# A change to a kernel

A Trainium2 kernel in raw Bass. Each change is traced through the code before it is run; then its result is given, and at the end why.

## The inputs

From the reference program:

~~~python
D_MODEL = 1024
BATCH = 1
SEQ = 256
DEPTH = 2
ATT_HEADS = 4
D_ATT = D_MODEL // 2
ATT_DV = D_ATT // ATT_HEADS
ATT_DK = ATT_DV // 2
CC_CH = D_MODEL // 4
CC_GROUPS = 4
CC_K = 31
SC_CH = D_MODEL // 4
SC_K = 3
D_MIX = D_ATT + CC_CH + SC_CH
Q_COLS = ATT_HEADS * 2 * ATT_DK
K_COLS = ATT_HEADS * 2 * ATT_DK
V_COLS = ATT_HEADS * ATT_DV
CC_COLS = 2 * CC_CH
SC_COLS = 3 * SC_CH
D_IN = Q_COLS + K_COLS + V_COLS + CC_COLS + SC_COLS
D_FF = ((8 * D_MODEL // 3 + 255) // 256) * 256
MEM_LEN = 256
XA_HEADS = 4
XA_HD = D_MODEL // XA_HEADS
Q_BLOCK = 128
EPS = 1e-6
kernel_name = "hymba_style_diffattn_conformer_shortconv_hybrid"
_drawn_inputs = setup_inputs
def setup_inputs(seed: int = 0) -> dict:
    key = jax.random.key(seed)
    ks = iter(jax.random.split(key, 40))
    def nrm(shape, scale):
        return jax.random.normal(next(ks), shape, jnp.float32) * scale
    def gain(shape):
        return 1.0 + nrm(shape, 0.02)
    L, D, F = DEPTH, D_MODEL, D_FF
    return {
        "x": nrm((BATCH, SEQ, D), 1.0),
        "mem": nrm((BATCH, MEM_LEN, D), 1.0),
        "ffn1_norm": gain((L, D)),
        "ffn1_w_gate": nrm((L, D, F), D ** -0.5),
        "ffn1_w_up": nrm((L, D, F), D ** -0.5),
        "ffn1_w_down": nrm((L, F, D), F ** -0.5),
        "mix_norm": gain((L, D)),
        "w_in": nrm((L, D, D_IN), D ** -0.5),
        "lam_q1": nrm((L, ATT_DK), 0.1),
        "lam_k1": nrm((L, ATT_DK), 0.1),
        "lam_q2": nrm((L, ATT_DK), 0.1),
        "lam_k2": nrm((L, ATT_DK), 0.1),
        "diff_subln": gain((L, ATT_DV)),
        "cc_dw": nrm((L, CC_K, CC_CH), CC_K ** -0.5),
        "cc_dw_b": nrm((L, CC_CH), 0.01),
        "cc_ln_g": gain((L, CC_CH)),
        "cc_ln_b": nrm((L, CC_CH), 0.01),
        "sc_dw": nrm((L, SC_K, SC_CH), SC_K ** -0.5),
        "w_out": nrm((L, D_MIX, D), D_MIX ** -0.5),
        "xa_norm": gain((L, D)),
        "mem_norm": gain((L, D)),
        "xa_wq": nrm((L, D, XA_HEADS * XA_HD), D ** -0.5),
        "xa_wkv": nrm((L, D, 2 * XA_HEADS * XA_HD), D ** -0.5),
        "xa_wo": nrm((L, XA_HEADS * XA_HD, D), D ** -0.5),
        "ffn2_norm": gain((L, D)),
        "ffn2_w_gate": nrm((L, D, F), D ** -0.5),
        "ffn2_w_up": nrm((L, D, F), D ** -0.5),
        "ffn2_w_down": nrm((L, F, D), F ** -0.5),
        "final_norm": gain((D,)),
    }
def setup_inputs(seed=0):
    import zlib
    import numpy as np
    out = dict(_drawn_inputs(seed))
    spreads = {}
    factors = {'ffn1_norm': 3.739,
     'lam_q1': 3.103,
     'lam_k2': 2.801,
     'diff_subln': 4.854,
     'cc_dw_b': 7.347,
     'cc_ln_g': 6.607,
     'cc_ln_b': 8.0,
     'xa_norm': 8.0,
     'mem_norm': 8.0,
     'ffn2_norm': 6.05,
     'final_norm': 2.745}
    for name, (base, spread) in spreads.items():
        noise = np.random.default_rng([zlib.crc32(name.encode()), seed]).standard_normal(out[name].shape)
        drawn = base * np.exp(spread * noise) if base else spread * noise
        out[name] = __import__('jax').numpy.asarray(drawn.astype(out[name].dtype))
    for name, factor in factors.items():
        out[name] = (out[name] * factor).astype(out[name].dtype)
    return out
~~~

## The kernel

This version passes the check below. Parts that the changes do not touch are left out, as marked.

~~~python
from contextlib import ExitStack
import concourse.bass as bass
from concourse import mybir
F32 = mybir.dt.float32
F32R = mybir.dt.float32r
BF16 = mybir.dt.bfloat16
ALU = mybir.AluOpType
ACT = mybir.ActivationFunctionType
AX_X = mybir.AxisListType.X
P = 128
EPS = 1e-6
NORMS = ("ffn1_norm", "mix_norm", "xa_norm", "ffn2_norm", "mem_norm")
D, T, L, F = 1024, 256, 2, 2816
HEADS, DK, DV = 4, 64, 128
CC, KC, KS = 256, 31, 3
XH, XD = 4, 256
KD = D // P
TT = T // P
N = 512
# ... lines 20 to 48 left out
        for ks, c in head_order(4 * l + 3 * f):
# ... lines 50 to 64 left out
RING_BLOCKS = [((l,) + name, width) for l in range(L) for name, width in layer_blocks(l)]
INDEX = {name: i for i, (name, width) in enumerate(RING_BLOCKS)}
def ring_places():
    place, before, at = [], [], 0
    for i, (_, w) in enumerate(RING_BLOCKS):
        at = 0 if at + w > RING else at
# ... lines 71 to 77 left out
SHIFT = 16
# ... lines 79 to 122 left out
K_ID = 0
# ... lines 124 to 129 left out
        self.sem, self.order, self.n, self.next = sem, {e: i for i, e in enumerate(events)}, len(events), 0
        assert len(self.order) == self.n
    def one(self, event):
        assert self.order[event] == self.next % self.n, event
        self.next += 1
        return 1
    def at(self, layer, event):
        return layer * self.n + self.order[event] + 1
def hymba_kernel(nc, x_d, mem_d, memT_d, w_d, par_d, const_d, fin_d, out_d):
    ctx = ExitStack()
    with ctx:
        def sb(name, shape, dt=F32):
            return ctx.enter_context(nc.sbuf_tensor(name, shape, dt))
        def sem(name):
            return ctx.enter_context(nc.semaphore(name))
# ... lines 145 to 148 left out
        def signals(name, events):
            return Signals(sem(name), events)
# ... lines 151 to 161 left out
        m, hq = halves(0), halves(SHIFT)
# ... lines 163 to 165 left out
        ident = const[:, K_ID:K_ID + P]
# ... lines 167 to 173 left out
        eps = sb("eps", [P, 8])
        ssq = sb("ssq", [P, 2, TT])
        var = sb("var", [P, TT])
        mean_sq = sb("mean_sq", [P, TT])
        ones = sb("ones", [P, 2])
        rinv = sb("rinv", [P, TT])
# ... lines 180 to 182 left out
        xs = sb("xs", [P, TT])
# ... lines 184 to 188 left out
        qk_hi = sb("qk_hi", [P, 2 * HEADS, T], F32R)
        hq_hi, hq_lo = hq[:, :, 0, :], hq[:, :, 1, :]
# ... lines 191 to 197 left out
        rinv_bc = scratch[:, 7 * T:8 * T]
        rinv_sq = scratch[:, 6 * T:7 * T]
        v_sb = sb("v_sb", [P, TT, N])
        u_sb = sb("u_sb", [P, TT, CC])
        gbc, sums = overlay(("gbc", [P, TT, N], F32), ("sums", [P, TT, N], F32R))
        gch = sb("gch", [P, TT, CC])
        sig = sb("sig", [P, TT, CC])
        u_pad = sb("u_pad", [P, 2, KC - 1 + T])
        s_pad = sb("s_pad", [P, 2, KS - 1 + T])
        gbT = sb("gbT", [P, 2, T])
        on_sb = sb("on_sb", [P, TT, HEADS, DV])
        acc = sb("acc", [P, 2, T])
        acc2 = sb("acc2", [P, 2, T])
        halves_sum = acc2
        rms = sb("rms", [P, TT])
        root = sb("root", [P, TT])
# ... lines 214 to 217 left out
        accs = sb("accs", [P, 2, T])
        sq = sig
        std = sb("std", [P, T])
        s_sb = gbc
# ... lines 222 to 228 stand in the diff
        probT = sb("probT", [P, 4, P])
        k_sb = on_sb[:, :, :, :].rearrange("p t h d -> p (t h d)").rearrange("p (h t) -> p h t", h=HEADS)
# ... lines 231 to 240 left out
        rmem_bc = sb("rmem_bc", [P, T])
        rden = sb("rden", [P, HEADS])
        lam2 = sb("lam2", [P, 2])
        elam = sb("elam", [P, 2])
# ... lines 245 to 250 left out
        G = [GG[:, i, :] for i in range(4)]
        DD = ctx.enter_context(nc.psum_tensor("D", [P, 4, N], F32))
        DB = [DD[:, i, :] for i in range(4)]
# ... lines 254 to 267 left out
        s_blk = sem("block_multiplied")
# ... lines 269 to 272 left out
        s_mrbc = sem("rmem_broadcast")
# ... lines 274 to 278 left out
        s_ssq = sem("ssq_ready")
        s_first = sem("first_tile_squares_ready")
        s_rinv = sem("rinv_ready")
        s_diag = sem("diag_ready")
        s_bc = sem("rinv_in_psum")
        s_rbc = sem("rinv_broadcast")
        s_tail = sem("tail_copied")
# ... lines 286 to 292 stand in the diff
        s_silu = sem("silu_ready")
# ... lines 294 to 301 left out
        s_gained = sem("x_times_final_gain")
# ... lines 303 to 320 stand in the diff
        SLOPES = [2.0 ** (-8.0 * (h + 1) / HEADS) for h in range(HEADS)]
# ... lines 322 to 345 left out
        def summed(l, f, c):
            stages = [(j // 2, j % 2) for j in range(2 * l + f + 1)]
# ... lines 348 to 357 stand in the diff
            return (2, 3) if twos(l, f, c) else (gu_bank(l, f, c),)
# ... lines 359 to 365 left out
        def tok(t):
# ... lines 367 to 373 stand in the diff
        def x_columns(p):
# ... lines 375 to 385 left out
        U, GATE, GB, GC, HS = G[0], G[1], G[2], G[3], DB[0]
        SELF_K = (G[0], G[1])
        def twice(row):
            return row.rearrange("p (b t) -> p b t", b=1).to_broadcast([P, 2, T])
# ... lines 390 to 395 stand in the diff
        S_BANKS = (DD[:, 0:2, :], GG[:, 0:2, :], GG[:, 2:4, :])
        Q_BANKS = (DB[1], DB[2])
# ... lines 398 to 477 left out
        def _(pool):
            def rsqrt(out, mean_sq, v, n):
                nc.gpsimd.tensor_tensor(v, mean_sq, eps[:, 0:n], ALU.add)
                pool.drain()
                return nc.gpsimd.tensor_tensor(out, v, half[:, 0:n], ALU.pow)
            nc.gpsimd.memset(ident, 1.0)
            pool.drain()
            nc.gpsimd.affine_select(ident, ident, [[-1, P]], ALU.is_equal, 0.0, base=0, channel_multiplier=1
# ... lines 486 to 492 stand in the diff
            nc.gpsimd.memset(u_pad[:, :, :], 0.0)
# ... lines 494 to 516 stand in the diff
                    last = nc.gpsimd.tensor_tensor(qslopes[:, t, :], slopes[:, :], rms[:, t:t + 1].to_broadcast([P, HEADS]),
                                                   ALU.mult)
                last.then_inc(att_pool.sem, att_pool.one("bias"))
                for t in range(TT):
                    squares = (att_act, att_dve)[t]
                    pool.wait_ge(squares.sem, squares.at(l, f"sso{t}"))
                    nc.gpsimd.tensor_tensor(varo[:, t, :], sso[:, t, :], over_dv[:, 0:HEADS], ALU.mult)
# ... lines 524 to 530 stand in the diff
            def split_block(i):
                if BEFORE[i]:
                    act.wait_ge(s_blk, BEFORE[i])
                act.wait_ge(w_in[i % LOADS], landed(i))
                A(w_hi[:, part_hi(i)], w_raw[:, part(i)], ACT.Copy).then_inc(s_hi, 1)
            def split(l, stage, n):
                split_block(INDEX[l, stage, n] if stage[:3] == "ffn" else INDEX[l, stage, 0] + n)
            def first_hi_part(ks):
                for k in ks:
# ... lines 540 to 542 left out
                    A(a_hi[:, k, :], first_x(k), ACT.Copy, scale=gain(NORMS[0], k)).then_inc(s_ahi, 1)
            def norm_start(q):
                def high(j):
                    act.wait_ge(s_xup, 4 * (q - 1) + j + 1)
                    for k in (2 * j, 2 * j + 1):
# ... lines 548 to 554 stand in the diff
                high(2)
                squares(1)
# ... lines 557 to 565 stand in the diff
                    A(x[:, j::4, :], pair(DB[j]), ACT.Copy).then_inc(s_xcopy, 1)
            def first_norm():
                parts = head_parts(0)
                def part_of(p, c):
                    split(0, "ffn1", ("gu", c) + parts[p])
                def second_tile_squares(n):
                    act.drain()
                    for p in ((0, 1, 2), (3, 4))[n]:
                        act.wait_ge(s_x[p], x_landed(p))
                    return A(junk[:, 0:N], x_rows[:, 1, n * N:(n + 1) * N], ACT.Square, scale=D ** -0.5,
                             accum_out=ssq[:, n, 1:2])
                first_hi_part(range(1))
                part_of(0, 1)
                part_of(1, 0)
                first_hi_part(range(1, 2))
                part_of(1, 1)
                part_of(2, 0)
                first_hi_part(range(2, 4))
                part_of(2, 1)
                part_of(3, 0)
                part_of(3, 1)
                first_hi_part(range(*parts[4]))
                second_tile_squares(0)
                part_of(4, 0)
                first_hi_part(range(*parts[5]))
                part_of(5, 0)
                part_of(4, 1)
                second_tile_squares(1).then_inc(s_ssq, 1)
                part_of(5, 1)
                split(0, "ffn1", ("gu", 2, 0, 2))
# ... lines 596 to 602 stand in the diff
            def copy_tail(l, f, c):
                act.wait_ge(s_blk, gu_end(l, f, c))
                A(tail[:, :, :], GG[:, two_banks(l, f, c), T:], ACT.Copy).then_inc(s_tail, 1)
            def silu(l, f, c):
                act.wait_ge(s_gu, chunk(l, f, c))
                A(sg[:, :], gu[:, 0, :], ACT.Silu).then_inc(s_silu, 1)
# ... lines 609 to 619 stand in the diff
                act.wait_ge(s_par, 16 * l + 16)
                A(m_hi[:, k, :], m_raw[:, k, :], ACT.Copy, scale=gain("mem_norm", k)).then_inc(s_mhi, 1)
            def memory_squares(t):
                act.drain()
# ... lines 624 to 627 left out
            def ffn(l, f):
                stage = f"ffn{f + 1}"
                if (l, f) == (0, 0):
                    first_norm()
                else:
# ... lines 633 to 639 stand in the diff
                        act.wait_ge(s_sum, summed(l, f, 0))
# ... lines 641 to 667 left out
            def mixer(l):
                def q_hi(ch):
                    act.wait_ge(s_blk, INDEX[l, "in", 0] + 8 + ch)
                    A(qk_hi[:, 2 * ch:2 * ch + 2, :], pair(Q_BANKS[ch]), ACT.Copy
# ... lines 672 to 685 stand in the diff
                split(l, "in", 7)
# ... lines 687 to 690 left out
                last.then_inc(conv_act.sem, conv_act.one("sc0"))
                split(l, "in", 9)
                q_hi(0)
# ... lines 694 to 699 stand in the diff
                for g, (t, h0, n) in enumerate(GROUPS):
                    W = P * (t + 1)
                    for i in range(n):
# ... lines 703 to 716 stand in the diff
                    last = A(v_sb[:, t, :], G[2 + t][:, :], ACT.Copy, scale=rinv[:, t:t + 1])
                last.then_inc(att_act.sem, att_act.one("v"))
                act.wait_ge(att_dve.sem, att_dve.at(l, "lam2"))
                A(elam[:, :], lam2[:, :], ACT.Exp).then_inc(att_act.sem, att_act.one("elam"))
# ... lines 721 to 766 left out
                last.then_inc(att_act.sem, att_act.one("sso0"))
# ... lines 768 to 771 left out
                act.wait_ge(conv_dve.sem, conv_dve.at(l, "acc"))
                A(a_hi[:, A_ATT, :], halves_sum[:, 0, :], ACT.Copy).then_inc(conv_act.sem, conv_act.one("acchi"))
# ... lines 774 to 777 left out
                last.then_inc(att_act.sem, att_act.one("on0"))
                split(l, "kv", 7)
                act.wait_ge(conv_dve.sem, conv_dve.at(l, "sc"))
                A(a_hi[:, A_SC:A_SC + 2, :], accs[:, :, :], ACT.Copy).then_inc(conv_act.sem, conv_act.one("schi"))
                act.wait_ge(conv_dve.sem, conv_dve.at(l, "sq"))
                A(a_hi[:, A_ATT + 2, :], halves_sum[:, 1, :], ACT.Copy).then_inc(conv_act.sem, conv_act.one("sqhi"))
# ... lines 784 to 786 left out
                act.wait_ge(conv_pe.sem, conv_pe.at(l, "var"))
                A(std[:, :], VAR[:, 0:T], ACT.Sqrt, bias=eps[:, 0:1]).then_inc(conv_act.sem, conv_act.one("std"))
                split(l, "out", 1)
                o_copy(1)
                act.wait_ge(conv_dve.sem, conv_dve.at(l, "norm"))
# ... lines 792 to 794 left out
                A(a_hi[:, A_CC:A_CC + 2, :], sq[:, :, :], ACT.Copy).then_inc(conv_act.sem, conv_act.one("cchi"))
                v_hi(3)
                def o_hi(t):
                    act.wait_ge(att_pe.sem, att_pe.at(l, f"oT{t}"))
                    A(a_hi[:, A_ATT:, tok(t)], G[2 + t][:, :].rearrange("p (h t) -> p h t", h=HEADS), ACT.Copy,
                      scale=gsub[:, 0:1]).then_inc(att_act.sem, att_act.one(f"oT{t}"))
# ... lines 801 to 808 left out
# ... lines 809 to 822 stand in the diff
                        last = A(e_sb[:, h % 2, t, :], s_sb[:, t, 0:T], ACT.Exp, bias=nmx[:, 0, 2 * (h % 2) + t:2 * (h % 2) + t + 1],
                                 accum_out=den[:, 2 * (h % 2) + t:2 * (h % 2) + t + 1])
                    last.then_inc(xa_act.sem, xa_act.one(f"exp{h}"))
# ... lines 826 to 889 left out
        def _(dve):
# ... lines 891 to 895 left out
            def split(l, stage, n):
                split_block(INDEX[l, stage, n] if stage[:3] == "ffn" else INDEX[l, stage, 0] + n)
# ... lines 898 to 901 left out
            def x_update(q, j):
# ... lines 903 to 906 left out
                xs = x[:, 2 * j:2 * j + 2, :]
# ... lines 908 to 918 left out
            def channel_squares(q):
                dve.wait_ge(s_sq, 4 * q)
                V.tensor_tensor(v_sb[:, :, :], v_sb[:, :, :], gbc[:, :, :], ALU.add)
# ... lines 922 to 938 stand in the diff
                V.tensor_copy(w_hi[:, part_hi(0)], w_raw[:, part(0)]).then_inc(s_first_w, 1)
                dve.drain()
# ... lines 941 to 946 left out
                def first_tile_squares(n):
                    for p in ((0, 1, 2), (3, 4))[n]:
                        dve.wait_ge(s_x[p], x_landed(p))
                    xs = x_rows[:, 0, n * N:(n + 1) * N]
# ... lines 951 to 975 left out
# ... lines 976 to 989 stand in the diff
                for t in range(TT):
                    last = V.scalar_tensor_tensor(diag_lo[:, tok(t)], ident, rinv[:, t:t + 1], diag_hi[:, tok(t)].bitcast(F32),
                                                  ALU.mult, ALU.subtract)
                last.then_inc(s_diag, 1)
            def pair_sum(l, f, c):
                dve.wait_ge(s_tail, summed(l, f, c))
                V.tensor_tensor(gu[:, :, :], GG[:, two_banks(l, f, c), 0:T], tail[:, :, :], ALU.add
# ... lines 997 to 1003 stand in the diff
                    dve.wait_ge(s_blk, gu_end(l, f, c))
                V.tensor_tensor(gu[:, :, :], gu[:, :, :] if twos(l, f, c) else pair(G[gu_bank(l, f, c)]),
# ... lines 1006 to 1019 left out
            def ffn(l, f):
                stage = f"ffn{f + 1}"
                if (l, f) == (0, 0):
                    first_norm()
                else:
# ... lines 1025 to 1031 stand in the diff
                    pair_scale(l, f, 0)
                    hidden(l, f, 0)
                    if twos(l, f, 1):
                        dve.drain()
# ... lines 1036 to 1059 left out
            def mixer(l):
# ... lines 1061 to 1064 left out
                for i in range(2):
                    q, k = C_LAM + 2 * i * DK, C_LAM + (2 * i + 1) * DK
                    last = V.scalar_tensor_tensor(lamj[:, i, :], par[:, q:q + DK], 1.0, par[:, k:k + DK],
# ... lines 1068 to 1078 stand in the diff
                V.tensor_tensor(u_pad[:, :, KC - 1:], pair(U), sig[:, :, :], ALU.mult
                                ).then_inc(conv_dve.sem, conv_dve.one("u"))
                dve.drain()
# ... lines 1082 to 1096 left out
                    dve.wait_ge(conv_act.sem, conv_act.at(l, "sc0"))
# ... lines 1098 to 1113 left out
                def k_lo(ch):
                    dve.wait_ge(att_act.sem, att_act.at(l, f"k{ch}"))
                    h = slice(HEADS + 2 * ch, HEADS + 2 * ch + 2)
                    V.tensor_tensor(qk_lo[:, h, :], k_sb[:, 2 * ch:2 * ch + 2, :], qk_hi[:, h, :].bitcast(F32), ALU.subtract
                                    ).then_inc(att_dve.sem, att_dve.one(f"klo{ch}"))
                taps(range(0, 2))
                split(l, "in", 6)
                taps(range(2, 4))
# ... lines 1122 to 1127 stand in the diff
                dve.wait_ge(s_blk, INDEX[l, "in", 0] + 7)
                V.tensor_tensor(s_pad[:, :, KS - 1:], pair(HS), gch[:, :, :], ALU.mult
# ... lines 1130 to 1167 left out
                        dve.wait_ge(att_pool.sem, att_pool.at(l, "bias"))
                        dve.wait_ge(att_act.sem, att_act.at(l, "dist"))
# ... lines 1170 to 1205 left out
                dve.wait_ge(att_act.sem, att_act.at(l, "elam"))
# ... lines 1207 to 1224 left out
                                ).then_inc(conv_dve.sem, conv_dve.one("acc"))
                combine(2)
                dve.wait_ge(conv_act.sem, conv_act.at(l, "acchi"))
# ... lines 1228 to 1231 left out
                dve.wait_ge(conv_pe.sem, conv_pe.at(l, "mean"))
# ... lines 1233 to 1239 left out
                dve.wait_ge(conv_act.sem, conv_act.at(l, "schi"))
                V.tensor_tensor(a_lo[:, A_SC:A_SC + 2, :], accs[:, :, :], a_hi[:, A_SC:A_SC + 2, :].bitcast(F32),
                                ALU.subtract).then_inc(conv_dve.sem, conv_dve.one("sclo"))
                dve.wait_ge(conv_act.sem, conv_act.at(l, "sqhi"))
# ... lines 1244 to 1248 left out
                dve.wait_ge(conv_act.sem, conv_act.at(l, "std"))
# ... lines 1250 to 1253 left out
                last.then_inc(conv_dve.sem, conv_dve.one("norm"))
# ... lines 1255 to 1257 left out
                dve.wait_ge(conv_act.sem, conv_act.at(l, "cchi"))
# ... lines 1259 to 1276 left out
            def cross(l):
# ... lines 1278 to 1288 stand in the diff
                    for t in range(TT):
                        V.tensor_tensor_reduce(s_sb[:, t, 0:T], XA_S[h][:, t * T:(t + 1) * T], rmem_bc[:, :], xs[:, t:t + 1],
                                               -3.0e38, ALU.mult, ALU.max, mx[:, t:t + 1])
                    dve.drain()
# ... lines 1293 to 1301 left out
                def pT_lo(h):
                    dve.wait_ge(xa_act.sem, xa_act.at(l, f"pT{h}"))
                    k = slice(2 * (h % 2), 2 * (h % 2) + 2)
                    V.tensor_tensor(p_lo[:, k, :], pair(XA_PT[h]), p_hi[:, k, :].bitcast(F32), ALU.subtract
                                    ).then_inc(xa_dve.sem, xa_dve.one(f"pT{h}"))
                def oT_lo(h):
                    dve.wait_ge(xa_act.sem, xa_act.at(l, f"oT{h}"))
# ... lines 1309 to 1318 stand in the diff
                split(l, "o", 0)
                normalise(0)
# ... lines 1321 to 1327 stand in the diff
                oT_lo(0)
# ... lines 1329 to 1340 left out
                for i in heads(l, "ffn2")[1:3]:
# ... lines 1342 to 1349 stand in the diff
                ffn(l, 0)
# ... lines 1351 to 1381 left out
        def _(pe):
# ... lines 1383 to 1448 left out
            def token_down(l, stage, i, hi, lo, k):
                whi, wlo = weights(INDEX[l, stage, i])
                for c in range(2):
                    for t in range(TT):
# ... lines 1453 to 1459 stand in the diff
                          start=k % 4 == 0, stop=False, is_transpose=True, skip_group_check=True)
            def first_x_transposes(ks):
                p = [p[0] for p in X_PARTS].index(ks[0])
                pe.wait_ge(s_x[p], x_landed(p))
                for k in ks:
# ... lines 1465 to 1485 stand in the diff
                        out = banks[d // 2][:, d % 2 * T:(d % 2 + 1) * T]
                        w = slice(n * N + d * P, n * N + (d + 1) * P)
                        M(out, whi[:, w], a_hi[:, k, :], start=k == 0 and d % 2 == 0, stop=False, skip_group_check=True)
                        M(out, whi[:, w], a_lo[:, k, :], start=False, stop=False, skip_group_check=True)
                        last = M(out, wlo[:, w], a_hi[:, k, :], start=False, stop=k == KD - 1, skip_group_check=True)
                last.then_inc(s_blk, 1)
# ... lines 1492 to 1498 stand in the diff
                    if k == KD // 2 + 1 and between is not None:
                        between()
                    if ready is not None:
                        pe.wait_ge(s_alo, ready + k + 1)
# ... lines 1503 to 1509 left out
            def head_columns_high_first(hi, lo, i, bank):
# ... lines 1511 to 1518 left out
                for k in range(KD):
                    for d in range(2):
                        w = slice(k * T + d * P, k * T + (d + 1) * P)
                        last = M(bank[:, d * T:(d + 1) * T], wlo[:, w], hi[:, k, :], start=False, stop=k == KD - 1,
                                 skip_group_check=True)
                return last
# ... lines 1525 to 1531 stand in the diff
                                            ready=8 * q if h == 0 else None)
                        if (i, h) == (3, 0):
                            last.then_inc(xa_pe.sem, xa_pe.one("q0"))
                    last.then_inc(s_blk, 1)
# ... lines 1536 to 1692 left out
            def rest_by_token(l, f):
# ... lines 1694 to 1708 left out
                for t, at, end in ENDS:
                    for n, k in enumerate(((STEPS - 2) % SLOTS_H, LAST % SLOTS_H)):
                        last = token_products(at // N, t, hT_hi, hT_lo, whi, wlo, n, k, n == 1)
# ... lines 1712 to 1738 stand in the diff
                PRODUCTS = ((qk_hi, qk_hi), (qk_hi, qk_lo), (qk_lo, qk_hi))
# ... lines 1740 to 1761 left out
                        pe.wait_ge(att_act.sem, att_act.at(l, "o0"))
# ... lines 1763 to 1773 left out
                def moment(event, k, bank):
                    pe.wait_ge(conv_dve.sem, conv_dve.at(l, {"mean": "acclo", "var": "sqlo"}[event]))
                    M(bank[:, 0:T], mean_r[:, :], a_hi[:, k, :], start=True, stop=False)
                    M(bank[:, 0:T], mean_r[:, :], a_lo[:, k, :], start=False, stop=True
                      ).then_inc(conv_pe.sem, conv_pe.one(event))
                BETWEEN = {5: lambda: moment("mean", A_ATT, MEAN), 6: lambda: moment("var", A_ATT + 2, VAR)}
                def kv(i):
                    if i == 2:
# ... lines 1782 to 1789 stand in the diff
                    if i < 4:
                        whi, wlo = weights(INDEX[l, "kv", i])
                        head_columns(m_hi, m_lo, whi, wlo, K_BANKS[i], range(KD), T).then_inc(s_blk, 1)
                        return
                    wide(l, "kv", i, m_hi, m_lo, kv_banks(i // 2), range(4 * (i % 2), 4 * (i % 2) + 4),
                         between=BETWEEN.get(i), at_end=begin_out if i == 7 else None)
                def begin_out():
                    pe.wait_ge(conv_dve.sem, conv_dve.at(l, "sclo"))
                    pe.wait_ge(att_act.sem, att_act.at(l, "o1"))
# ... lines 1799 to 1830 left out
                pe.wait_ge(att_dve.sem, att_dve.at(l, "oT1"))
# ... lines 1832 to 1882 left out
                pe.wait_ge(xa_dve.sem, xa_dve.at(l, "oT3"))
# ... lines 1884 to 1903 left out
    at = 0
# ... lines 1905 to 1963 left out
        dist = (t * P + np.arange(P))[:, None] - np.arange(T)[None, :]
# ... lines 1965 to 1980 left out
~~~

## The check

Each version is built for the chip and then run in the instruction-level simulator with its race detector on. The run must end, and the outputs must be finite and agree with the reference within bounds. A version can fail by a data race, a semaphore race, a deadlock, NaN or inf, wrong values, a read of memory that it has not written, or a refusal by the build. The simulator fills memory that was never written with NaN and refuses most reads of bytes that still belong to an earlier tile.

## Change 1, to the kernel above

~~~diff
--- before.py
+++ after.py
@@ -222,7 +222,6 @@
         s_groups = (gbc[:, :, :], zqk[:, 0, :, :], zqk[:, 1, :, :])
         e_sb = sb("e_sb", [P, 2, 2, T])
         squared = (v_sb, gbc)
-        channel_sum = v_sb[:, 1, 0:T]
         spread_sum = sums[:, :, :].rearrange("p t n -> p (t n)")[:, 0:2 * T].rearrange("p (a t) -> p a t", a=2)
         junk = e_sb[:, :, :, :].rearrange("p c a t -> p (c a t)")
         e_pair = e_sb[:, :, :, :].rearrange("p c a t -> p c (a t)")
@@ -286,7 +285,6 @@
         s_sum = sem("gate_up_summed")
         s_sq = sem("squares_of_channels_ready")
         s_chsum = sem("squares_summed")
-        s_stat = sem("mean_squares_in_psum")
         s_spread = sem("spread_root_ready")
         s_xcopy = sem("x_copied_from_psum")
         s_gu = sem("gate_up_scaled")
@@ -303,18 +301,18 @@
         s_fin = [sem(f"final_ready{i}") for i in range(4)]
         s_mhi = sem("mem_hi_ready")
         s_mlo = sem("mem_lo_ready")
-        conv_pe = signals("conv_pe", ["r", "mean", "var"])
-        conv_act = signals("conv_act", ["r", "sig", "sc0", "acchi", "schi", "sqhi", "std", "cchi"])
+        conv_pe = signals("conv_pe", ["tokens", "mean", "var"])
+        conv_act = signals("conv_act", ["rsq", "sig", "sc0", "acchi", "schi", "sqhi", "std", "cchi"])
         conv_dve = signals("conv_dve", ["gate", "u", "gb", "s", "sc", "acc", "acclo", "sq", "sclo", "sqlo", "norm", "cclo"])
         att_pe = signals("att_pe", "S0 S1 S2 aT0 pv0 aT1 pv1 aT2 pv2 oT0 oT1".split())
-        att_act = signals("att_act", ("q0 q1 dist k0 k1 v elam exp0 kv0 kv1 aT0 exp1 kv2 o0 sso0 kv3 aT1 exp2 on0 kv4 aT2 o1 kv5 "
+        att_act = signals("att_act", ("q0 q1 k0 tokens k1 dist v elam exp0 kv0 kv1 aT0 exp1 kv2 o0 sso0 kv3 aT1 exp2 on0 kv4 aT2 o1 kv5 "
                                       "oT0 oT1").split())
         att_dve = signals("att_dve", ("lam2 qlo0 qlo1 k0 k1 klo0 klo1 max0 max1 lam a0 kvlo0 kvlo1 max2 a1 kvlo2 a2 kvlo3 kvlo4 "
                                       "sso1 kvlo5 on1 oT0 oT1").split())
         att_pool = signals("att_pool", ["bias", "ro0", "ro1"])
         xa_pe = signals("xa_pe", "q0 S0 S1 pT0 pT1 pv0 S2 pv1 S3 pT2 pT3 pv2 pv3".split())
         xa_act = signals("xa_act", "hq0 hq1 exp0 exp1 hq2 pT0 hq3 pT1 oT0 oT1 exp2 exp3 pT2 pT3 oT2 oT3".split())
-        xa_dve = signals("xa_dve", "hq0 hq1 max0 p0 max1 p1 pT0 hq2 hq3 pT1 oT0 max2 oT1 p2 max3 p3 pT2 pT3 oT2 oT3".split())
+        xa_dve = signals("xa_dve", "hf0 hf1 hq0 hq1 max0 p0 max1 p1 hf2 pT0 hf3 hq2 hq3 pT1 oT0 max2 oT1 p2 max3 p3 pT2 pT3 oT2 oT3".split())
         SCALE = DK ** -0.5
         XSCALE = XD ** -0.5
         GROUPS = ((0, 0, 4), (1, 0, 2), (1, 2, 2))
@@ -348,10 +346,6 @@
             return sum(twos(*s, n) for s in stages for n in range(c + 1 if s == (l, f) else STEPS))
         def two_banks(l, f, c):
             return slice(0, 2) if last_stage(l, f"ffn{f + 1}") and c % 2 == 0 else slice(2, 4)
-        def norms_by_token(q):
-            return (0, 1, 2, None, None, 3, 4, None)[q] + 1
-        def spread(q):
-            return q % 4 in (0, 3)
         def gu_bank(l, f, c):
             return (c + sum(twos(l, f, n) for n in range(c))) % 4
         def banks_of(l, f, c):
@@ -367,7 +361,6 @@
             return slice(t * P, (t + 1) * P)
         def first_x(k):
             return DB[k % 4][:, k // 4 * T:(k // 4 + 1) * T]
-        STAT_BANKS = (DB[1], DB[1], DB[3], DB[1])
         def channels(d):
             return DB[d // 2][:, d % 2 * T:(d % 2 + 1) * T]
         STORED = ((0, 0, N), (0, N, D), (1, 0, N), (1, N, D))
@@ -390,6 +383,9 @@
         def pair(bank):
             return bank[:, :].rearrange("p (k t) -> p k t", k=2)
         HQ = (G[0], G[1], DB[0], DB[2])
+        HQ_F = (u_sb, gbT, accs, acc)
+        def factor(q):
+            return std if q % 4 == 2 else rinv_bc
         XA_S = G
         XA_PT = (G[2], G[3], G[0], G[1])
         XA_O = G
@@ -486,7 +482,7 @@
                                     ).then_inc(s_id, 1)
             nc.gpsimd.memset(half[:, :], -0.5)
             nc.gpsimd.memset(over_dv[:, :], 1.0 / DV)
-            nc.gpsimd.memset(root[:, :], 0.5)
+            nc.gpsimd.memset(root[:, :], -1.0)
             nc.gpsimd.memset(per_root[:, :], SCALE)
             for h in range(HEADS):
                 nc.gpsimd.memset(slopes[:, h:h + 1], -SLOPES[h] / SCALE)
@@ -494,23 +490,21 @@
             nc.gpsimd.memset(s_pad[:, :, :], 0.0)
             nc.gpsimd.memset(eps[:, :], EPS).then_inc(s_init, 1)
             pool.drain()
-            def norm(l, phase):
-                pool.wait_ge(s_ssq, norms_by_token(4 * l + phase))
-                if (l, phase) == (0, 0):
-                    pool.wait_ge(s_first, 2)
-                    nc.gpsimd.tensor_tensor(mean_sq[:, :], ssq[:, 0, :], ssq[:, 1, :], ALU.add)
-                    pool.drain()
+            def first_norm():
+                pool.wait_ge(s_ssq, 1)
+                pool.wait_ge(s_first, 2)
+                nc.gpsimd.tensor_tensor(mean_sq[:, :], ssq[:, 0, :], ssq[:, 1, :], ALU.add)
+                pool.drain()
                 rsqrt(rinv[:, :], mean_sq[:, :], var[:, :], TT).then_inc(s_rinv, 1)
             for l in range(L):
                 if l == 0:
-                    norm(l, 0)
+                    first_norm()
                     pool.drain()
                     pool.wait_ge(s_ssm, 1)
                     rsqrt(rmem[:, :], ssm[:, :], var[:, :], TT).then_inc(s_rmem, 1)
                     pool.drain()
-                norm(l, 1)
-                pool.drain()
-                nc.gpsimd.tensor_tensor(rms[:, :], var[:, :], root[:, :], ALU.pow)
+                pool.wait_ge(att_act.sem, att_act.at(l, "tokens"))
+                nc.gpsimd.tensor_tensor(rms[:, :], rinv[:, :], root[:, :], ALU.pow)
                 nc.gpsimd.tensor_tensor(qscale[:, :], rinv[:, :], per_root[:, :], ALU.mult)
                 pool.drain()
                 for t in range(TT):
@@ -524,7 +518,6 @@
                     pool.drain()
                     rsqrt(ro[:, t, :], varo[:, t, :], varo[:, t, :], HEADS
                           ).then_inc(att_pool.sem, att_pool.one(f"ro{t}"))
-                norm(l, 2)
         @block.scalar
         def _(act):
             A = nc.scalar.activation
@@ -548,7 +541,7 @@
                         A(a_hi[:, k, :], x[:, k, :], ACT.Copy, scale=gain(NORMS[q % 4], k)).then_inc(s_ahi, 1)
                 def squares(j):
                     A(squared[j // 2][:, j % 2, :], x[:, 2 * j:2 * j + 2, :].rearrange("p k t -> p (k t)"), ACT.Square,
-                      scale=(CC / D if spread(q) else 1 / D) ** 0.5).then_inc(s_sq, 1)
+                      scale=(CC / D) ** 0.5).then_inc(s_sq, 1)
                 high(0)
                 high(1)
                 squares(0)
@@ -557,9 +550,6 @@
                 high(3)
                 squares(2)
                 squares(3)
-            def mean_squares(q):
-                act.wait_ge(s_stat, norms_by_token(q) - 1)
-                A(mean_sq[:, :], STAT_BANKS[q % 4][:, 0:TT], ACT.Copy).then_inc(s_ssq, 1)
             def copy_first_x(banks):
                 act.wait_ge(s_alo, KD)
                 for j in banks:
@@ -596,7 +586,7 @@
                 split(0, "ffn1", ("gu", 2, 2, 4))
                 split(0, "ffn1", ("gu", 2, 4, 8))
                 copy_first_x(range(1))
-                broadcast(0, 0)
+                broadcast()
                 split(0, "ffn1", ("gu", 3, 0, 4))
                 silu(0, 0, 0)
                 hidden_hi(0, 0, 0)
@@ -609,11 +599,11 @@
             def hidden_hi(l, f, c):
                 act.wait_ge(s_h, chunk(l, f, c))
                 A(hT_hi[:, c % SLOTS_H, :], hT[:, :], ACT.Copy).then_inc(s_hhi, 1)
-            def spread_root(l, f):
-                act.wait_ge(s_bc, 2 * l + f + 1)
-                A(rinv_bc[:, :], DB[1][:, 0:T], ACT.Sqrt, bias=eps[:, 0:1]).then_inc(s_spread, 1)
-            def broadcast(l, f):
-                act.wait_ge(s_bc, 2 * l + f + 1)
+            def spread_root(q):
+                act.wait_ge(s_bc, q + 1)
+                A(factor(q)[:, :], DB[1][:, 0:T], ACT.Sqrt, bias=eps[:, 0:1]).then_inc(s_spread, 1)
+            def broadcast():
+                act.wait_ge(s_bc, 1)
                 A(rinv_bc[:, :], DB[0][:, 0:T], ACT.Copy, scale=float(CC)).then_inc(s_rbc, 1)
             def memory_hi(l, k):
                 act.wait_ge(s_mraw, 16 * l + 16)
@@ -633,7 +623,7 @@
                     norm_start(4 * l + 3 * f)
                     split(l, stage, ("gu", 2, 0, 8))
                     split(l, stage, ("gu", 3, 0, 8))
-                    spread_root(l, f)
+                    spread_root(4 * l + 3 * f)
                     if twos(l, f, 0):
                         copy_tail(l, f, 0)
                     if twos(l, f, 1):
@@ -672,14 +662,11 @@
                       ).then_inc(att_act.sem, att_act.one(f"q{ch}"))
                 norm_start(4 * l + 1)
                 split(l, "in", 4)
-                mean_squares(4 * l + 1)
+                spread_root(4 * l + 1)
+                A(junk[:, 0:8], eps[:, :], ACT.Sigmoid)
                 split(l, "in", 5)
-                A(junk[:, 0:8], eps[:, :], ACT.Sigmoid)
-                act.wait_ge(conv_pe.sem, conv_pe.at(l, "r"))
-                A(rinv_bc[:, :], DB[3][:, T:], ACT.Copy)
-                A(rinv_sq[:, :], DB[3][:, T:], ACT.Square).then_inc(conv_act.sem, conv_act.one("r"))
-                if l == 0:
-                    A(rmem_bc[:, :], DB[3][:, 0:T], ACT.Copy).then_inc(s_mrbc, 1)
+                act.wait_ge(s_rbc, 4 * l + 2)
+                A(rinv_sq[:, :], rinv_bc[:, :], ACT.Square).then_inc(conv_act.sem, conv_act.one("rsq"))
                 act.wait_ge(conv_dve.sem, conv_dve.at(l, "gate"))
                 A(sig[:, :, :], sig[:, :, :], ACT.Sigmoid).then_inc(conv_act.sem, conv_act.one("sig"))
                 split(l, "in", 6)
@@ -694,6 +681,19 @@
                 split(l, "in", 10)
                 q_hi(1)
                 split(l, "in", 11)
+                def self_k_hi(ch):
+                    act.wait_ge(att_dve.sem, att_dve.at(l, f"k{ch}"))
+                    A(qk_hi[:, HEADS + 2 * ch:HEADS + 2 * ch + 2, :], k_sb[:, 2 * ch:2 * ch + 2, :], ACT.Copy
+                      ).then_inc(att_act.sem, att_act.one(f"k{ch}"))
+                self_k_hi(0)
+                split(l, "in", 12)
+                act.wait_ge(conv_pe.sem, conv_pe.at(l, "tokens"))
+                if l == 0:
+                    A(rmem_bc[:, :], DB[3][:, 0:T], ACT.Copy).then_inc(s_mrbc, 1)
+                A(rinv[:, :].rearrange("p (t c) -> p t c", c=1), DB[3][:, T:].rearrange("p (t c) -> p t c", t=TT)[:, :, 0:1],
+                  ACT.Copy).then_inc(att_act.sem, att_act.one("tokens"))
+                self_k_hi(1)
+                split(l, "kv", 0)
                 act.wait_ge(att_pool.sem, att_pool.at(l, "bias"))
                 if l == 0:
                     act.wait_ge(s_const, 16)
@@ -703,14 +703,6 @@
                         last = A(s_groups[g][:, 0, i * W:(i + 1) * W], const[:, K_DIST + t * T:K_DIST + t * T + W], ACT.Copy,
                                  scale=qslopes[:, t, h0 + i:h0 + i + 1])
                 last.then_inc(att_act.sem, att_act.one("dist"))
-                def self_k_hi(ch):
-                    act.wait_ge(att_dve.sem, att_dve.at(l, f"k{ch}"))
-                    A(qk_hi[:, HEADS + 2 * ch:HEADS + 2 * ch + 2, :], k_sb[:, 2 * ch:2 * ch + 2, :], ACT.Copy
-                      ).then_inc(att_act.sem, att_act.one(f"k{ch}"))
-                split(l, "in", 12)
-                self_k_hi(0)
-                split(l, "kv", 0)
-                self_k_hi(1)
                 split(l, "kv", 1)
                 act.wait_ge(s_blk, INDEX[l, "in", 0] + 13)
                 for t in range(TT):
@@ -809,14 +801,12 @@
             def cross(l):
                 norm_start(4 * l + 2)
                 split(l, "q", 4)
+                spread_root(4 * l + 2)
+                A(junk[:, 0:8], eps[:, :], ACT.Exp)
                 split(l, "q", 5)
-                mean_squares(4 * l + 2)
                 def hq_hi_part(h):
-                    if h == 0:
-                        act.wait_ge(xa_pe.sem, xa_pe.at(l, "q0"))
-                    else:
-                        act.wait_ge(s_blk, INDEX[l, "q", 0] + 3 + h)
-                    A(hq_hi[:, 2 * h:2 * h + 2, :], pair(HQ[h]), ACT.Copy).then_inc(xa_act.sem, xa_act.one(f"hq{h}"))
+                    act.wait_ge(xa_dve.sem, xa_dve.at(l, f"hf{h}"))
+                    A(hq_hi[:, 2 * h:2 * h + 2, :], HQ_F[h][:, :, :], ACT.Copy).then_inc(xa_act.sem, xa_act.one(f"hq{h}"))
                 def exp(h):
                     act.wait_ge(xa_dve.sem, xa_dve.at(l, f"max{h}"))
                     for t in range(TT):
@@ -922,17 +912,14 @@
                 dve.drain()
                 V.tensor_tensor(v_sb[:, 1, :], v_sb[:, 0, :], v_sb[:, 1, :], ALU.add)
                 dve.drain()
-                if not spread(q):
-                    V.tensor_tensor(channel_sum, v_sb[:, 1, 0:T], v_sb[:, 1, T:], ALU.add).then_inc(s_chsum, 1)
-                    return
                 V.tensor_tensor(spread_sum[:, 0, :], v_sb[:, 1, 0:T], v_sb[:, 1, T:], ALU.add)
                 V.tensor_tensor(v_sb[:, 0, 0:T], v_sb[:, 1, 0:T], v_sb[:, 1, T:], ALU.add)
                 dve.drain()
                 V.tensor_tensor(spread_sum[:, 1, :], v_sb[:, 0, 0:T], spread_sum[:, 0, :].bitcast(F32), ALU.subtract
                                 ).then_inc(s_chsum, 1)
-            def spread_inverse(l, f):
-                dve.wait_ge(s_spread, 2 * l + f)
-                V.reciprocal(rinv_bc[:, :], rinv_bc[:, :]).then_inc(s_rbc, 1)
+            def spread_inverse(q):
+                dve.wait_ge(s_spread, q)
+                V.reciprocal(factor(q)[:, :], factor(q)[:, :]).then_inc(s_rbc, 1)
                 dve.drain()
             def first_norm():
                 dve.wait_ge(w_in[0], 16)
@@ -976,14 +963,14 @@
                 split(0, "ffn1", ("gu", 2, 0, 2))
                 split(0, "ffn1", ("gu", 2, 2, 4))
                 dve.wait_ge(s_id, 1)
-                rinv_diag(0, 0)
+                rinv_diag()
                 split(0, "ffn1", ("gu", 2, 4, 8))
                 pair_scale(0, 0, 0)
                 split(0, "ffn1", ("gu", 3, 0, 4))
                 hidden(0, 0, 0)
                 hidden_lo(0, 0, 0)
-            def rinv_diag(l, f):
-                dve.wait_ge(s_rinv, norms_by_token(4 * l + 3 * f))
+            def rinv_diag():
+                dve.wait_ge(s_rinv, 1)
                 for t in range(TT):
                     V.tensor_scalar(diag_hi[:, tok(t)], ident, rinv[:, t:t + 1], None, ALU.mult)
                 dve.drain()
@@ -997,7 +984,7 @@
                                 ).then_inc(s_sum, 1)
             def pair_scale(l, f, c):
                 if c == 0:
-                    dve.wait_ge(s_rbc, 2 * l + f + 1)
+                    dve.wait_ge(s_rbc, 4 * l + 3 * f + 1)
                 if twos(l, f, c):
                     dve.drain()
                 else:
@@ -1025,7 +1012,7 @@
                     norm_lo(4 * l + 3 * f)
                     channel_squares(4 * l + 3 * f)
                     split(l, stage, ("gu", 2, 0, 8))
-                    spread_inverse(l, f)
+                    spread_inverse(4 * l + 3 * f)
                     if twos(l, f, 0):
                         pair_sum(l, f, 0)
                     split(l, stage, ("gu", 3, 0, 8))
@@ -1068,11 +1055,11 @@
                                                   ALU.mult, ALU.mult, accum_out=lam2[:, i:i + 1])
                 last.then_inc(att_dve.sem, att_dve.one("lam2"))
                 V.tensor_scalar(gsub[:, :], col(C_SUB), col(C_REST), -1.0, ALU.mult, ALU.mult)
-                split(l, "in", 5)
-                dve.wait_ge(conv_act.sem, conv_act.at(l, "r"))
+                spread_inverse(4 * l + 1)
                 dve.wait_ge(s_blk, INDEX[l, "in", 0] + 4)
                 V.tensor_tensor(sig[:, :, :], pair(GATE), twice(rinv_bc), ALU.mult
                                 ).then_inc(conv_dve.sem, conv_dve.one("gate"))
+                split(l, "in", 5)
                 dve.wait_ge(conv_act.sem, conv_act.at(l, "sig"))
                 V.tensor_tensor(sig[:, :, :], sig[:, :, :], twice(rinv_bc), ALU.mult)
                 dve.drain()
@@ -1122,6 +1109,7 @@
                 split(l, "in", 7)
                 dve.wait_ge(s_blk, INDEX[l, "in", 0] + 6)
                 V.tensor_tensor(gbT[:, :, :], pair(GB), twice(rinv_bc), ALU.mult)
+                dve.wait_ge(conv_act.sem, conv_act.at(l, "rsq"))
                 V.tensor_tensor(gch[:, :, :], pair(GC), twice(rinv_sq), ALU.mult
                                 ).then_inc(conv_dve.sem, conv_dve.one("gb"))
                 taps(range(4, 7))
@@ -1278,11 +1266,18 @@
                 norm_lo(4 * l + 2)
                 channel_squares(4 * l + 2)
                 split(l, "q", 4)
-                split(l, "q", 5)
+                spread_inverse(4 * l + 2)
+                def hq_scaled(h):
+                    if h == 0:
+                        dve.wait_ge(xa_pe.sem, xa_pe.at(l, "q0"))
+                    else:
+                        dve.wait_ge(s_blk, INDEX[l, "q", 0] + 3 + h)
+                    V.tensor_tensor(HQ_F[h][:, :, :], pair(HQ[h]), twice(factor(4 * l + 2)), ALU.mult
+                                    ).then_inc(xa_dve.sem, xa_dve.one(f"hf{h}"))
                 def hq_lo_part(h):
                     dve.wait_ge(xa_act.sem, xa_act.at(l, f"hq{h}"))
                     k = slice(2 * h, 2 * h + 2)
-                    V.tensor_tensor(hq_lo[:, k, :], pair(HQ[h]), hq_hi[:, k, :].bitcast(F32), ALU.subtract
+                    V.tensor_tensor(hq_lo[:, k, :], HQ_F[h][:, :, :], hq_hi[:, k, :].bitcast(F32), ALU.subtract
                                     ).then_inc(xa_dve.sem, xa_dve.one(f"hq{h}"))
                 def row_max(h):
                     dve.wait_ge(xa_pe.sem, xa_pe.at(l, f"S{h}"))
@@ -1309,10 +1304,11 @@
                     k = slice(2 * h, 2 * h + 2)
                     V.tensor_tensor(a_lo[:, k, :], pair(XA_O[h]), a_hi[:, k, :].bitcast(F32), ALU.subtract
                                     ).then_inc(xa_dve.sem, xa_dve.one(f"oT{h}"))
-                dve.wait_ge(s_rinv, norms_by_token(4 * l + 2))
-                V.tensor_scalar(xs[:, :], rinv[:, :], XSCALE, None, ALU.mult)
+                hq_scaled(0)
+                hq_scaled(1)
                 hq_lo_part(0)
                 hq_lo_part(1)
+                split(l, "q", 5)
                 if l == 0:
                     dve.wait_ge(s_mrbc, 1)
                 row_max(0)
@@ -1321,7 +1317,9 @@
                 row_max(1)
                 split(l, "o", 1)
                 normalise(1)
+                hq_scaled(2)
                 pT_lo(0)
+                hq_scaled(3)
                 hq_lo_part(2)
                 hq_lo_part(3)
                 pT_lo(1)
@@ -1342,8 +1340,8 @@
                     split_block(i)
                 x_update(4 * l + 2, 0)
                 split_block(heads(l, "ffn2")[3])
-            lamj = v_sb[:, 0, 0:2 * DK].rearrange("p (a k) -> p a k", a=2)
-            V.memset(ones[:, :], 1.0)
+            lamj = u_sb[:, 0, 0:2 * DK].rearrange("p (a k) -> p a k", a=2)
+            V.memset(xs[:, :], XSCALE)
             V.memset(acc[:, 0, 0:P], 0.0).then_inc(s_zero, 1)
             dve.wait_ge(s_init, 1)
             for l in range(L):
@@ -1453,7 +1451,7 @@
                         last = token_products(c, t, hi, lo, whi, wlo, 0, k, False)
                 last.then_inc(s_blk, 1)
             def residual_by_token():
-                pe.wait_ge(s_spread, 2 * L - 1)
+                pe.wait_ge(s_spread, 4 * L - 1)
                 for k in range(KD):
                     for t in range(TT):
                         M(DB[2 * (k // 4) + t][:, k % 4 * P:(k % 4 + 1) * P], x[:, k, tok(t)], ident,
@@ -1465,21 +1463,13 @@
                     for t in range(TT):
                         last = TR(first_x(k)[:, tok(t)], x_rows[:, t, k * P:(k + 1) * P], ident)
                     last.then_inc(s_xT, 1)
-            def mean_squares(q):
-                pe.wait_ge(s_chsum, q)
-                for t in range(TT):
-                    last = M(STAT_BANKS[q % 4][:, t:t + 1], channel_sum[:, tok(t)], ones[:, 0:1], start=t == 0, stop=True,
-                             skip_group_check=True)
-                last.then_inc(s_stat, 1)
             def spread_mean_squares(q):
                 pe.wait_ge(s_chsum, q)
                 M(DB[1][:, 0:T], mean_r[:, :], spread_sum[:, 0, :], start=True, stop=False)
                 M(DB[1][:, 0:T], mean_r[:, :], spread_sum[:, 1, :], start=False, stop=True).then_inc(s_bc, 1)
-            def four_columns(i, banks, ks, ready=None, between=None):
+            def four_columns(i, banks, ks, ready=None):
                 whi, wlo = weights(i)
                 for n, k in enumerate(ks):
-                    if n == 1 and between is not None:
-                        between()
                     if ready is not None:
                         pe.wait_ge(s_alo, ready + k + 1)
                     for d in range(4):
@@ -1492,7 +1482,7 @@
             def first_blocks(l, q):
                 for i in range(4):
                     if i == 3:
-                        mean_squares(q)
+                        spread_mean_squares(q)
                     four_columns(INDEX[l, "in", i], (U, GATE), range(2 * i, 2 * i + 2), ready=8 * q)
             def head_columns(hi, lo, whi, wlo, bank, ks, width, at=0, ready=None, between=None):
                 for k in ks:
@@ -1525,7 +1515,7 @@
             def first_queries(l, q):
                 for i in range(4):
                     if i == 3:
-                        mean_squares(q)
+                        spread_mean_squares(q)
                     whi, wlo = weights(INDEX[l, "q", i])
                     for h in range(2):
                         last = head_columns(a_hi, a_lo, whi, wlo, HQ[h], range(2 * i, 2 * i + 2), N, at=h * T,
@@ -1712,27 +1702,27 @@
                     last.then_inc(s_piece, 1)
             def mixer(l):
                 first_blocks(l, 4 * l + 1)
-                def factors():
-                    pe.wait_ge(s_rinv, norms_by_token(4 * l + 1))
+                def tokens():
                     if l == 0:
                         pe.wait_ge(s_rmem, 1)
                         for t in range(TT):
                             TR(DB[3][:, tok(t)], rmem[:, t:t + 1].to_broadcast([P, P]), ident)
                     for t in range(TT):
-                        last = TR(DB[3][:, T + t * P:T + (t + 1) * P], rinv[:, t:t + 1].to_broadcast([P, P]), ident)
-                    last.then_inc(conv_pe.sem, conv_pe.one("r"))
-                four_columns(INDEX[l, "in", 4], (GB, GC), range(4), between=factors)
+                        last = TR(DB[3][:, T + t * P:T + (t + 1) * P], rinv_bc[:, tok(t)], ident)
+                    last.then_inc(conv_pe.sem, conv_pe.one("tokens"))
+                four_columns(INDEX[l, "in", 4], (GB, GC), range(4))
                 four_columns(INDEX[l, "in", 5], (GB, GC), range(4, 8))
                 def head_pair(i, bank):
                     whi, wlo = weights(INDEX[l, "in", i])
                     head_columns(a_hi, a_lo, whi, wlo, bank, range(KD), T).then_inc(s_blk, 1)
                 head_pair(6, HS)
-                pe.wait_ge(conv_act.sem, conv_act.at(l, "r"))
+                pe.wait_ge(conv_act.sem, conv_act.at(l, "rsq"))
                 head_pair(7, Q_BANKS[0])
                 head_pair(8, Q_BANKS[1])
                 pe.wait_ge(conv_dve.sem, conv_dve.at(l, "u"))
                 head_pair(9, SELF_K[0])
                 head_pair(10, SELF_K[1])
+                tokens()
                 pe.wait_ge(conv_dve.sem, conv_dve.at(l, "gb"))
                 wide(l, "in", 11, a_hi, a_lo, G[2:4], range(4))
                 wide(l, "in", 12, a_hi, a_lo, G[2:4], range(4, 8))
@@ -1782,8 +1772,8 @@
                         pe.wait_ge(att_dve.sem, att_dve.at(l, "max1"))
                     if i in (4, 6):
                         pe.wait_ge(att_dve.sem, att_dve.at(l, f"kvlo{i // 2 - 1}" if i == 4 else "kvlo3"))
-                    if (l, i) == (0, 0):
-                        pe.wait_ge(s_mrbc, 1)
+                    if i == 1:
+                        pe.wait_ge(att_act.sem, att_act.at(l, "tokens"))
                     if i == 2:
                         head_columns_high_first(m_hi, m_lo, INDEX[l, "kv", i], K_BANKS[i]).then_inc(s_blk, 1)
                         return
~~~

### Trace

1. The diff, hunk by hunk.
 - `channel_sum` and `s_stat` go. `conv_pe`, `conv_act`, `att_act` and `xa_dve` change their event lists.
 - `norms_by_token`, `spread` and `STAT_BANKS` go. `HQ_F = (u_sb, gbT, accs, acc)` and `factor(q)` (`std` for q%4==2, else `rinv_bc`) arrive.
 - Pool: `root` becomes -1.0, only the first norm remains, and `rms` comes from `rinv` after `tokens`.
 - ACT: one scale for squares, `spread_root(q)` for every later norm, `rsq`, a `rinv` copy from DB[3], and `dist` moved later.
 - DVE: `spread_inverse(q)`, `hq_scaled`, `lamj` moved to `u_sb`, `xs` set once, `ones` no longer set.
 - PE: `spread_mean_squares` (DB[1]) in mixer and cross, `tokens()` into DB[3] after block 10, and the kv guard moved from i==0 to i==1.

2. Semaphore counts. `s_bc`: the first norm gives 1, each later q adds one, so q ends at q+1, and `spread_root` waits `q + 1`. `s_spread`: q=1 gives 1, and `spread_inverse` waits `q`. `s_rbc`: the first `broadcast` gives 1 and q gives q+1. In the mixer ACT waits `4 * l + 2`: 2 for l=0 and 6 for l=1 (q=5). `pair_scale` waits 4l+3f+1: 1, 4, 5, 8 for q=0, 3, 4, 7. `residual_by_token` waits `4 * L - 1` = 7, and q=1..7 give seven increments. `s_chsum` is counted by q as before. All agree.

3. Event order, which `Signals.one` asserts. ACT issues q0, q1, k0, tokens, k1, dist, v, as listed. It issues rsq, sig, sc0, as listed. DVE in cross issues hf0 hf1 hq0 hq1 max0 p0 max1 p1 hf2 pT0 hf3 hq2 hq3 pT1, as listed. PE's `tokens` precedes mean and var. No assertion fires.

4. Arithmetic. Squares carry CC/D, and the first norm's `scale=float(CC)` on a copy out of the same matrix path fits a `mean_r` of 1/CC; the FFN norms already use this pair. DB[1] holds the mean, Sqrt with bias eps then reciprocal gives rinv. `rms` = rinv^-1 = sqrt(mean+eps), as var^0.5 was. In cross, queries are scaled before the split, so `xs` need only be `XSCALE`; each score gets each factor once.

5. Is `tokens` the right transpose? `rinv_bc[:, tok(t)]` has the same 128 token values in every partition. Its transpose puts value j in all columns of partition j. DB[3][:, 256:512] viewed as t=2, c=128, column 0 gives [P,2,1], matching `rinv` viewed with c=1. Two columns, two tiles: right.

6. DB[1] in the mixer is Q_BANKS[0]. Could `head_pair(7, Q_BANKS[0])` write while ACT reads the mean? PE waits `conv_act` rsq. ACT issues rsq after `s_rbc`, which DVE raises after `s_spread`, raised by the DB[1] read. Closed. In cross, the earlier users of DB[1] are read before `s_chsum` can rise, since the squares need all of x. Queries 0..3 write G[0], G[1] only, so the bank is free; HQ's other banks are DB[0] and DB[2].

7. DB[3] and the moved kv guard. The removed line held `(l, i) == (0, 0)` on `s_mrbc`, and the new one holds only i == 1. K_BANKS is left out, so could kv block 0 write DB[3] while ACT still reads it? ACT's code runs the `rmem_bc` copy, the `rinv` copy, `self_k_hi(1)`, then `split(l, "kv", 0)`. PE needs that split's high half for kv 0. The Trainium skill says ScalarE's queue is strict FIFO and that an engine-attached update fires on completion, so both DB[3] reads are over before kv block 0 has its weights. This holds whichever bank kv 0 takes, and i == 1 waits explicitly.

8. `rinv_bc` as a PE operand. PE waits rsq before block 7; rsq follows `s_rbc`, so the value is in place. Who overwrites it next? A printed writer in shared scratch, though not shown to reach `rinv_bc`, is the `dist` writing of the `s_groups`, which waits `bias`; Pool gives that after `tokens`, which follows PE. The scratch overlay itself is left out.

9. `rinv` changes owner. Pool's first value is read by DVE for the diagonal, long before ACT's copy: that copy follows PE's tokens, hence `s_rbc`, the whole chain. Pool waits `tokens` before `rms` and `qscale`. ACT reads `rinv` as scale for v after waiting `bias`, itself after `tokens`, so the same-engine read is ordered by a semaphore. Layer 1's write comes after layer 0's `bias`, hence after Pool's reads.

10. The HQ_F buffers. `std`: DVE's layer norm read precedes DVE's `s_chsum` for q=2, which precedes ACT's write. `accs`: ACT's `schi` read is waited on by DVE's `sclo`. `acc`, `gbT`, `u_sb`: the printed uses lie on DVE or behind the same chain. ACT reads each in `hq_hi_part` after `hf{h}`, and `hq_lo_part` waits `hq{h}`, so layer 1 writes them after. `lamj` in `u_sb` is DVE's own. `hq_scaled` has one PSUM input and one SBUF input, legal for VectorE.

11. `sums` overlays `gbc`. DVE drains after its last gbc read and then writes `spread_sum`; PE reads; ACT's `dist` or DVE's `row_max` overwrite only after `s_bc`. The Exp on `junk` in cross likewise follows `s_bc`, which follows DVE's chsum and so the mixer's work. Printed readers of `ones` are all removed.

12. Circular waits. Cross: DVE's split "q",5 now follows `hq_lo_part(1)`, which needs blocks up to 3 and ACT's hq1; ACT split q5 before that, and no block 5 is needed. ACT's hq2 waits hf2, issued before DVE waits pT0; hf3 follows pT0, and ACT's hq3 comes after pT0. No cycle.
 Mixer: ACT's gate wait needs block 3 and the spread, both ahead of split 5's use. `self_k_hi(0)` now precedes ACT's split 12: if DVE split 12 before its k0, a cycle would form. DVE's lines there are left out; no printed line shows that order. PE's tokens need only blocks through 10, whose ACT splits come earlier.

13. Weighing. Nothing printed fails: counts, orders, banks and values agree. The riskiest access is ACT's late read of DB[3], closed by `split(l, "kv", 0)` standing behind it on ACT. The remaining doubt is the hidden DVE order around k0. The forecast is that the version passes.

Verdict before the run: it passes the check (chance of passing: 80 in 100).

### Result

The version passed the check. It also gave the right result on a Trainium2 chip.

## Why change 1 passed

A near version deadlocked:

~~~text
DeadlockException: Deadlock detected!
simulate(): machine quiescent with 58 timeline(s) still parked — deadlock:
  core 0 I-1248: parked on SemWait { wait: SyncWait { sync_type: semaphore, id: 182, ant_name: Some("xa_dve"), wait_mode: sem_ge_imm, wait_value: Some(10), wait_reg: None }, receive_overhead_ns: 8 }
  core 0 I-245: parked on SemWait { wait: SyncWait { sync_type: semaphore, id: 132, ant_name: Some("w_lo_ready"), wait_mode: sem_ge_imm, wait_value: Some(90), wait_reg: None }, receive_overhead_ns: 0 }
[cut]
~~~

From that version to this one:

~~~diff
--- before.py
+++ after.py
@@ -313,5 +313,5 @@
         xa_pe = signals("xa_pe", "q0 S0 S1 pT0 pT1 pv0 S2 pv1 S3 pT2 pT3 pv2 pv3".split())
         xa_act = signals("xa_act", "hq0 hq1 exp0 exp1 hq2 pT0 hq3 pT1 oT0 oT1 exp2 exp3 pT2 pT3 oT2 oT3".split())
-        xa_dve = signals("xa_dve", "hf0 hf1 hq0 hq1 max0 p0 max1 p1 pT0 hf2 hf3 hq2 hq3 pT1 oT0 max2 oT1 p2 max3 p3 pT2 pT3 oT2 oT3".split())
+        xa_dve = signals("xa_dve", "hf0 hf1 hq0 hq1 max0 p0 max1 p1 hf2 pT0 hf3 hq2 hq3 pT1 oT0 max2 oT1 p2 max3 p3 pT2 pT3 oT2 oT3".split())
         SCALE = DK ** -0.5
         XSCALE = XD ** -0.5
@@ -1318,6 +1318,6 @@
                 split(l, "o", 1)
                 normalise(1)
+                hq_scaled(2)
                 pT_lo(0)
-                hq_scaled(2)
                 hq_scaled(3)
                 hq_lo_part(2)
~~~

The tightest place is the handshake in `cross` between ScalarE and VectorE. The list `xa_act = signals("xa_act", "hq0 hq1 exp0 exp1 hq2 pT0 ...` together with the assert in `one` fixes ScalarE's order: `hq2` before `pT0`. After the change `hq_hi_part(2)` waits for `hf2`, while VectorE's `pT_lo(0)` waits for `xa_act` event `pT0`. VectorE must therefore raise `hf2` before it waits in `pT_lo(0)`. The line that does so is `hq_scaled(2)`, placed directly after `normalise(1)`.

The near version called `pT_lo(0)` first. ScalarE, in order, stood at `hf2`, and VectorE stood at `pT0`, which ScalarE would raise only afterwards. Counted in that version's list, `hf2` is the tenth event of `xa_dve` (`pT0` the ninth), which matches I-1248 parked on `xa_dve` with `wait_value: Some(10)`. The message names no engine, so ScalarE at `hf2` in layer 0 is the likely reading. The `w_lo_ready` wait for 90 is likely downstream, since VectorE had stopped. `hq_scaled(3)` may stay after `pT_lo(0)`, because `hq3` follows `pT0` on ScalarE.

The rule is from the code: two in-order engines must meet their mutual waits in compatible order. The list edit keeps the assert true and makes the counts that `at` returns for `hf2` and `pT0` follow the new order.

The trace in hindsight. The forecast was right. Step 12 decided it: "ACT's hq2 waits hf2, issued before DVE waits pT0; hf3 follows pT0" is exactly the order that the near version broke. 

Step 12 also left open VectorE's order around `k0` and block 12, whose lines are left out; the run settles that no deadlock arises there. Steps 8 and 10 rested partly on left-out lines: the scratch overlay, and some uses of `std`, `acc` and `gbT`. The passing check found no race in them. Step 7 did without `K_BANKS` by using ScalarE's order.

To carry over. When a change makes one engine wait for a new event from another, and the two already wait on each other, write both event lists side by side and confirm that each new event is raised before its producer waits for anything that the waiting engine issues later.
